# A change to a kernel

A Trainium2 kernel in Tile for eight cores. Each change is traced through the code before it is run; then its result is given, and at the end why.

## The inputs

From the reference program:

~~~python
D_MODEL = 1024
BATCH = 1
SEQ = 256
DEPTH = 1
N_META = 16
D_SSM = D_MODEL // 2
SSM_GROUP = 16
N_SSM_GROUPS = D_SSM // SSM_GROUP
SSM_STATE = 64
D_CONV = D_MODEL // 2
CONV_WIDTH = 31
N_EXPERTS = 32
TOP_K = 4
D_EXPERT = D_MODEL
SWIGLU_LIMIT = 7.0
SWIGLU_ALPHA = 1.702
RMS_EPS = 1e-6
LN_EPS = 1e-5
DT_MIN = 1e-3
DT_MAX = 1e-1
D_IN_PROJ = D_SSM + 2 * D_CONV + 2 * D_MODEL
kernel_name = "hybrid_s5_conformer_moe_block"
~~~

## The kernel

This version passes the check below. Parts that the changes do not touch are left out, as marked.

~~~python
import math
from concourse import mybir
import concourse.bass as bass
BF = mybir.dt.bfloat16
F32 = mybir.dt.float32
U32 = mybir.dt.uint32
ACT = mybir.ActivationFunctionType
ALU = mybir.AluOpType
CORES = ("core_a", "core_b", "hbm")
GROUPS = [list(range(8))]
SYNC = mybir.DependencyInfo(mybir.DependencyClass.Sync, mybir.DependencyReason.DATA)
D = 1024
NM = 16
T = 272
RMS_EPS = 1e-6
LN_EPS = 1e-5
DEPTH = 4
SBUF_BYTES = 206 * 1024
class Arena:
    def __init__(self, pool):
        self.pool, self.live = pool, []
    def __call__(self, shape, dt, name, a=0, b=99, at=None):
# ... lines 23 to 34 left out
        t = self.pool.tile(shape, dt, name=name, offset=off)
# ... lines 36 to 51 left out
def kernel(tc, ins, outs):
    with tc.sbuf_pool(name="arena", bufs=1) as pool:
        _kernel(tc, ins, outs, Arena(pool))
def _kernel(tc, ins, outs, al):
    nc = tc.nc
    V, A, G, P, S = nc.vector, nc.scalar, nc.gpsimd, nc.tensor, nc.sync
    mm = P.matmul
    TT = G.tensor_tensor
    TS = G.tensor_scalar
    pid = nc.partition_id()
    X = mybir.AxisListType.X
# ... lines 63 to 65 left out
    def ps(shape, name, tag, dt=F32):
        return mps.tile(shape, dt, name=name, tag=tag, bufs=1 if tag == "v" else 2)
# ... lines 68 to 80 left out
    wg = al([128, 8, 64], BF, "wg", 0, 2)
    wga = al([128, 8, 128], BF, "wga", 0, 4)
    wgb = al([128, 8, 128], BF, "wgb", 0, 4)
    craw = al([64, 2, 64], BF, "craw", 0, 3)
    dsk = al([128, 1], BF, "dsk", 0, 3)
# ... lines 86 to 99 left out
    bdn = al([4, D], BF, "bdn")
    warm = al([128, 4], F32, "warm")
    V.memset(warm[:], 0.0)
    A.activation(out=warm[:, 0:1], in_=warm[:, 1:2], func=ACT.Exp)
    A.dma_start(out=aim_b[:], in_=ins["ssm_a_im"][0].rearrange("(s b) p -> (b p) s", s=2))
    A.dma_start(out=are_b[:], in_=ins["ssm_a_re"][0].rearrange("(s b) p -> (b p) s", s=2))
    A.dma_start(out=xm[:], in_=ins["meta_tokens"][:, :])
    G.dma_start(out=gmix[:], in_=ins["norm_mix_g"][0].rearrange("(p k) -> p k", p=128))
    G.dma_start(out=xm8[:], in_=ins["meta_tokens"][:, :].rearrange("t (a n) -> (t a) n", a=8))
# ... lines 109 to 125 left out
    gup, dnp, pieces, slot = {}, {}, [], {}
    def wload(t, src):
        d = S.dma_start(out=t, in_=src)
        if len(pieces) >= DEPTH:
            tc.add_manual_dep(d.ins, pieces[-DEPTH].ins.name, SYNC, reason="stream depth")
        pieces.append(d)
    def load_expert(e, a):
        i = 0
        def piece(name):
            nonlocal i
            t = al([128, 2, 512], BF, name, a + i // 8 * 2 if a else 0, 99, at=slot.get((e - 3, i)))
            slot[e, i] = al.last
            i += 1
            return t
# ... lines 140 to 155 left out
    def load_all(e, a):
        for _ in load_expert(e, a):
            pass
    small = [
# ... lines 160 to 164 left out
        None,
        (wga[:], win[:, :, bass.ds(pid * 128 + 1536, 128)]),
        (wgb[:], win[:, :, bass.ds(pid * 128 + 2560, 128)]),
        (lng[:], ins["conv_ln_g"][0].rearrange("(p k) -> p k", p=128)),
        (lnb[:], ins["conv_ln_b"][0].rearrange("(p k) -> p k", p=128)),
# ... lines 170 to 196 left out
    ET = mybir.EngineType
# ... lines 198 to 203 left out
def _mixer(tc, e):
    nc, al, ps, ins = (e[n] for n in "nc al ps ins".split())
    V, A, G, P, mm, TT, TS, X = (e[n] for n in "V A G P mm TT TS X".split())
    mps = e["mps"]
    warm = e["warm"]
    (xt, xm, xm8, aim_b, are_b, ldt_b, gmix, bre, bim, wvu, wg, wga, wgb, craw, dsk, dwb, dwr, lng, lnb, grow, wlin,
     wgat, wcnv, wout, xo, rw_b, gfp, rb_b, cA, yA) = (e[n] for n in (
         "xt xm xm8 aim_b are_b ldt_b gmix bre bim wvu wg wga wgb craw dsk dwb dwr lng lnb grow wlin "
         "wgat wcnv wout xo rw_b gfp rb_b cA yA").split())
    def sm(name, b=3, n=2):
        return al([128, n], F32, name, 0, b)
# ... lines 215 to 220 left out
    wu = mps.tile([128, 302], F32, name="wu")
    def busy(n):
        for _ in range(n):
            mm(wu[:, 0:256], ones[:], onesb[:], start=True, stop=True)
# ... lines 225 to 231 left out
        G.affine_select(out=t[:], in_=t[:], pattern=[[-1, 128]], compare_op=ALU.is_equal, fill=0.0,
                        base=0, channel_multiplier=1)
    G.dma_start(out=bre[:], in_=ins["ssm_b_re"][0].rearrange("(s b) p h -> (b p) s h", s=2))
    G.dma_start(out=bim[:], in_=ins["ssm_b_im"][0].rearrange("(s b) p h -> (b p) s h", s=2))
# ... lines 236 to 253 left out
    V.tensor_reduce(out=s16[:], in_=identf[:].rearrange("p (t a) -> p t a", a=8), op=ALU.add, axis=X)
# ... lines 255 to 258 left out
        V.tensor_reduce(out=bcol[:], in_=identf[:].rearrange("p (e a) -> p a e", a=32)[:, 0:2], op=ALU.add, axis=X)
        V.tensor_reduce(out=sel[:, 0:16], in_=identf[:].rearrange("p (r a) -> p a r", a=16), op=ALU.add, axis=X)
    id2 = al([128, 64], BF, "id2", 0, 2)
    V.tensor_add(id2[:], ident[:, 0:64], ident[:, 64:128])
    V.tensor_scalar(out=id2[:], in0=id2[:], scalar1=0.5, scalar2=None, op0=ALU.mult)
    nident = al([128, 128], BF, "nident", 0, 3)
    V.tensor_scalar(out=nident[:], in0=identf[:], scalar1=-1.0, scalar2=None, op0=ALU.mult)
    dt_, lamh, th, tnh, thr, tmp2, phi, decay, em1, om = (
        sm(n) for n in ("dt_", "lamh", "th", "tnh", "thr", "tmp2", "phi", "decay", "em1", "om"))
    MAGIC = 12582912.0
    C1 = 6.28125
    C2 = 2 * math.pi - C1
    TURN = 6.28318
    A.activation(out=dt_[:], in_=ldt_b[:], func=ACT.Exp)
    A.activation(out=warm[:, 0:1], in_=warm[:, 1:2], func=ACT.Silu)
    V.tensor_tensor(out=th[:], in0=aim_b[:], in1=dt_[:], op=ALU.mult)
    V.tensor_scalar(out=tmp2[:], in0=th[:], scalar1=1.0 / (2 * math.pi), scalar2=MAGIC, op0=ALU.mult, op1=ALU.add)
    V.tensor_scalar(out=tmp2[:], in0=tmp2[:], scalar1=-MAGIC, scalar2=None, op0=ALU.add)
    V.scalar_tensor_tensor(out=thr[:], in0=tmp2[:], scalar=-C1, in1=th[:], op0=ALU.mult, op1=ALU.add)
    V.scalar_tensor_tensor(out=thr[:], in0=tmp2[:], scalar=-C2, in1=thr[:], op0=ALU.mult, op1=ALU.add)
    V.tensor_scalar(out=thr[:], in0=thr[:], scalar1=3.1415925, scalar2=-3.1415925, op0=ALU.min, op1=ALU.max)
    V.tensor_scalar(out=phi[:], in0=thr[:], scalar1=1.0 / (2 * math.pi), scalar2=None, op0=ALU.mult)
    V.tensor_tensor(out=lamh[:], in0=are_b[:], in1=dt_[:], op=ALU.mult)
    sth, shf = sm("sth"), sm("shf")
    A.activation(out=sth[:], in_=thr[:], func=ACT.Sin)
    A.activation(out=shf[:], in_=thr[:], func=ACT.Sin, scale=0.5)
    A.activation(out=tnh[:], in_=lamh[:], func=ACT.Tanh, scale=0.5)
    ang = al([128, 2, T], F32, "ang", 0, 2)
    frc = al([128, 2, T], F32, "frc", 0, 2)
    for s in range(2):
        V.tensor_scalar(out=ang[:, s], in0=iota_t[:], scalar1=phi[:, s:s + 1], scalar2=None, op0=ALU.mult)
    jk = al([128, D], BF, "jk", 0, 1)
    jk2 = al([128, D], BF, "jk2", 0, 1)
    A.activation(out=jk[:], in_=xt[:, 0], func=ACT.Square, scale=1.0 / 32, accum_out=ss[:, 0:1])
    V.scalar_tensor_tensor(out=jk2[:], in0=xt[:, 1], scalar=1.0 / D, in1=xt[:, 1], op0=ALU.mult, op1=ALU.mult,
                           accum_out=ss[:, 1:2])
    sm8 = sm("sm8", 1, 1)
    V.scalar_tensor_tensor(out=jk2[:, 0:128], in0=xm8[:], scalar=1.0 / D, in1=xm8[:], op0=ALU.mult, op1=ALU.mult,
                           accum_out=sm8[:])
    gmf = al([128, 8], F32, "gmf", 0, 1)
    G.tensor_copy(gmf[:], gmix[:])
    bx = al([128, 2, 2, 4, 16], BF, "bx", 0, 2)
    for c, b in ((0, bre), (1, bim)):
        G.tensor_tensor(out=bx[:, c], in0=b[:].unsqueeze(2).to_broadcast([128, 2, 4, 16]),
                        in1=mskB[:].unsqueeze(3).to_broadcast([128, 2, 4, 16]), op=ALU.mult)
    rs = sm("rs", 1, 3)
    hT = al([128, 8, T], BF, "hT", 0, 4)
    zvu = ps([128, T], "zvu", "z")
    zg = ps([64, T], "zg", "z")
    pts = {}
    def transpose(k):
        pts[k] = pt = ps([128, T], "pt", "tp", BF)
        for j in range(2):
            P.transpose(pt[:, 16 + 128 * j:144 + 128 * j], xt[:, j, k::8], ident[:])
        P.transpose(pt[:, 0:16], xm[:, k::8], ident[0:16, 0:16])
    def evac(k):
        if k % 2:
            A.activation(out=hT[:, k], in_=pts[k][:], func=ACT.Copy, scale=gmf[:, k:k + 1])
        else:
            V.tensor_scalar(out=hT[:, k], in0=pts[k][:], scalar1=gmf[:, k:k + 1], scalar2=None, op0=ALU.mult)
    def project(k):
        mm(zvu[:], wvu[:, k], hT[:, k], start=(k == 0), stop=(k == 7))
        mm(zg[:], wg[:, k], hT[:, k], start=(k == 0), stop=(k == 7))
    transpose(0)
    transpose(1)
    pss = ps([16, 1], "pss", "v")
    mm(pss[:], s16[:], sm8[:], start=True, stop=True)
    V.tensor_copy(ss[0:16, 2:3], pss[:])
    V.tensor_scalar(out=rs[:], in0=ss[:], scalar1=RMS_EPS, scalar2=None, op0=ALU.add)
    TT(out=rs[:], in0=rs[:], in1=nhalf[:], op=ALU.pow)
    nr, ni, q1, q2, q3, q4, den, ar, ai, cr, ci = (
# ... lines 330 to 342 left out
    for s in range(2):
        V.tensor_scalar(out=frc[:, s], in0=ang[:, s], scalar1=MAGIC, scalar2=None, op0=ALU.add)
        V.scalar_tensor_tensor(out=frc[:, s], in0=frc[:, s], scalar=-MAGIC, in1=ang[:, s], op0=ALU.add,
                               op1=ALU.subtract)
    A.activation(out=sinT[:], in_=frc[:], func=ACT.Sin, scale=-TURN)
    A.activation(out=ang[:], in_=frc[:], func=ACT.Abs)
    project(1)
    pb = ps([128, 2, 2, 128], "pb", "bu", BF)
# ... lines 351 to 357 left out
    evac(5)
    A.activation(out=cosT[:], in_=ang[:], func=ACT.Sin, scale=-TURN, bias=hpi[:])
    btl = al([128, 2, 2, 128], BF, "btl", 0, 3)
    A.copy(out=btl[64:128], in_=pb[64:128])
    project(3)
    pd = ps([128, 16], "pd", "bu", BF)
# ... lines 364 to 369 left out
        V.tensor_scalar(out=dgx[:, 16 + 128 * j:144 + 128 * j], in0=identf[:], scalar1=rs[:, j:j + 1], scalar2=None,
                        op0=ALU.mult)
    V.tensor_scalar(out=dgx[0:16, 0:16], in0=identf[0:16, 0:16], scalar1=rs[0:16, 2:3], scalar2=None, op0=ALU.mult)
# ... lines 373 to 378 left out
    evac(7)
    A.copy(out=cT[:], in_=pc[:])
    dwp = al([128, 16], BF, "dwp", 0, 2)
    V.tensor_copy(dwp[:], pd[:])
    dg = al([128, 16, 64], BF, "dg", 0, 3)
    G.tensor_tensor(out=dg[:], in0=id2[:].unsqueeze(1).to_broadcast([128, 16, 64]),
                    in1=dwp[:].unsqueeze(2).to_broadcast([128, 16, 64]), op=ALU.mult)
    V.tensor_scalar(out=om[:], in0=tnh[:], scalar1=-0.5, scalar2=0.5, op0=ALU.mult, op1=ALU.add)
    V.reciprocal(out=om[:], in_=om[:])
    V.reciprocal(out=den[:], in_=den[:])
    V.tensor_mul(em1[:], tnh[:], om[:])
    V.tensor_scalar(out=decay[:], in0=em1[:], scalar1=1.0, scalar2=None, op0=ALU.add)
    V.scalar_tensor_tensor(out=nr[:], in0=shf[:], scalar=-2.0, in1=shf[:], op0=ALU.mult, op1=ALU.mult)
    dskf, dwbf = sm("dskf", 3, 1), sm("dwbf", 3, 1)
    G.tensor_copy(dskf[64:128, :], dsk[64:128, :])
    G.tensor_copy(dwbf[0:64], dwb[:])
    TT(out=ar[:], in0=are_b[:], in1=den[:], op=ALU.mult)
    TT(out=ai[:], in0=aim_b[:], in1=den[:], op=ALU.mult)
    TT(out=nr[:], in0=decay[:], in1=nr[:], op=ALU.mult)
    TT(out=ni[:], in0=decay[:], in1=sth[:], op=ALU.mult)
    TT(out=nr[:], in0=nr[:], in1=em1[:], op=ALU.add)
    TT(out=q2[:], in0=ni[:], in1=ai[:], op=ALU.mult)
    TT(out=q1[:], in0=nr[:], in1=ar[:], op=ALU.mult)
    TT(out=q3[:], in0=ni[:], in1=ar[:], op=ALU.mult)
    TT(out=q4[:], in0=nr[:], in1=ai[:], op=ALU.mult)
    TT(out=cr[:], in0=q1[:], in1=q2[:], op=ALU.add)
    TT(out=ci[:], in0=q3[:], in1=q4[:], op=ALU.subtract)
    ctl = al([128, 3, 2, 64], BF, "ctl", 0, 3)
    ctt = al([128, 4, 2, 64], F32, "ctt", 1, 3)
    cm = al([128, 2, 2, 4], F32, "cm", 1, 3)
    for i, t in ((0, cr), (1, ci)):
        TT(out=cm[:, i], in0=mskB[:], in1=t[:].unsqueeze(2).to_broadcast([128, 2, 4]), op=ALU.mult)
    def cmul(o, c, i):
        TT(out=ctt[:, o].rearrange("p s (g h) -> p s g h", g=4),
           in0=cT[:, c].rearrange("p (g h) -> p g h", g=4).unsqueeze(1).to_broadcast([128, 2, 4, 16]),
           in1=cm[:, i].unsqueeze(3).to_broadcast([128, 2, 4, 16]), op=ALU.mult)
    cmul(0, 0, 0)
    cmul(1, 1, 1)
    TT(out=ctl[:, 0], in0=ctt[:, 0], in1=ctt[:, 1], op=ALU.subtract)
    TT(out=ctl[:, 1], in0=ctt[:, 1], in1=ctt[:, 0], op=ALU.subtract)
    cmul(2, 0, 1)
    cmul(3, 1, 0)
    TT(out=ctt[:, 2], in0=ctt[:, 2], in1=ctt[:, 3], op=ALU.add)
    TS(out=ctl[:, 2], in0=ctt[:, 2], scalar1=-1.0, scalar2=None, op0=ALU.mult)
    project(5)
    prs = ps([128, T], "prs", "v")
    mm(prs[:, 16:272], onesf[:], dgx[:, 16:272], start=True, stop=True)
    mm(prs[:, 0:16], onesf[0:16], dgx[0:16, 0:16], start=True, stop=True)
    project(6)
    project(7)
    rsb = al([128, T], F32, "rsb", 1, 4)
    A.copy(out=rsb[:], in_=prs[:])
    vu = al([128, T], BF, "vu", 2, 3)
    zgs = al([64, T], F32, "zgs", 2, 3)
    sg = al([64, T], F32, "sg", 2, 3)
    bs = al([128, 2, 2, T], BF, "bs", 2, 3)
    V.tensor_mul(zgs[:], zg[:], rsb[0:64])
    V.tensor_mul(vu[64:128], zvu[64:128], rsb[64:128])
    A.activation(out=sg[:], in_=zgs[:], func=ACT.Tanh, scale=0.5)
    zz = ps([128, 2, 256], "zz", "v")
    for i, w in ((0, wga), (1, wgb)):
        for k in range(8):
            mm(zz[:, i], w[:, k], hT[:, k, NM:T], start=(k == 0), stop=(k == 7))
    pbu = {}
    for c in range(2):
        for s in range(2):
            pbu[c, s] = p = ps([128, T], "pbu", "tp" if c else "bu")
            mm(p[:], btl[64:128, c, s, :], vu[64:128, :], start=True, stop=True)
    V.scalar_tensor_tensor(out=sg[:], in0=sg[:], scalar=1.0, in1=rsb[0:64], op0=ALU.add, op1=ALU.mult)
    V.tensor_tensor(out=c2[0:64, 30:302], in0=zvu[0:64, :], in1=sg[:], op=ALU.mult)
    V.tensor_copy(c2[64:128, 29:301], c2[0:64, 30:302])
    for c in range(2):
        for s in range(2):
            A.copy(out=bs[:, c, s], in_=pbu[c, s][:])
    sga = al([128, 256], F32, "sga", 3, 5)
    sgb = al([128, 256], F32, "sgb", 3, 5)
    for i, o in ((0, sga), (1, sgb)):
        V.tensor_mul(o[:], zz[:, i], rsb[:, NM:T])
        A.activation(out=o[:], in_=o[:], func=ACT.Tanh, scale=0.5)
    tb = al([128, 4, 2, T], BF, "tb", 3, 3)
    wr = al([128, 2, T], BF, "wr", 3, 3)
    wi = al([128, 2, T], BF, "wi", 3, 3)
    V.tensor_mul(tb[:, 0], bs[:, 0], cosT[:])
    V.tensor_mul(tb[:, 3], bs[:, 0], sinT[:])
    dgd = al([128, 64], BF, "dgd", 0, 3)
    V.tensor_scalar(out=dgd[64:128, :], in0=identf[64:128, 64:128], scalar1=dskf[64:128, :], scalar2=None,
                    op0=ALU.mult)
    V.tensor_mul(tb[:, 1], bs[:, 1], sinT[:])
    V.tensor_mul(tb[:, 2], bs[:, 1], cosT[:])
    V.tensor_scalar(out=sga[:], in0=sga[:], scalar1=0.25, scalar2=0.25, op0=ALU.mult, op1=ALU.add)
    V.tensor_scalar(out=sgb[:], in0=sgb[:], scalar1=0.5, scalar2=0.5, op0=ALU.mult, op1=ALU.add)
    pvs = {}
    def rotate(i, s):
        pvs[i, s] = p = ps([128, T], "pvs", "bu")
        mm(p[:], ident[:], tb[:, 2 * i, s], start=True, stop=False)
        mm(p[:], (nident if i else ident)[:], tb[:, 2 * i + 1, s], start=False, stop=True)
    def scan(i, s):
        V.tensor_tensor_scan(out=(wi if i else wr)[:, s], data0=decay[:, s:s + 1].to_broadcast([128, T]),
                             data1=pvs[i, s][:], initial=0.0, op0=ALU.mult, op1=ALU.add)
    busy(6)
    cps = ps([64, 256], "cps", "z")
    for j in range(16):
        mm(cps[:], dg[:, j, :], c2[:, 16 + 2 * j:272 + 2 * j], start=(j == 0), stop=(j == 15))
    exc = al([64, 256], BF, "exc", 3, 4)
    A.activation(out=exc[:], in_=cps[:], func=ACT.Identity, bias=dwbf[0:64])
    pat = dict(repeat="R (a k) f -> S (R a) k f", sizes={"k": 4})
    i1 = ex1.remote_dma_broadcast_einops(cA[:], exc[:], remote_sem=ex1.sems[0], **pat)
    A.activation(out=warm[:, 0:1], in_=warm[:, 1:2], func=ACT.Gelu)
    rotate(0, 0)
    rotate(1, 0)
    scan(0, 0)
    scan(1, 0)
    rotate(0, 1)
    pr = al([128, 4, 2, 256], BF, "pr", 3, 3)
    yps = ps([128, 256], "yps", "v")
    mm(yps[64:128, :], dgd[64:128, :], vu[64:128, NM:T], start=True, stop=False)
    def back(i, s, last=False):
        c, w, tr = ((0, wr, cosT), (1, wi, sinT), (2, wr, sinT), (2, wi, cosT))[i]
        V.tensor_mul(pr[:, i, s], w[:, s, NM:T], tr[:, s, NM:T])
        return lambda: mm(yps[64:128, :], ctl[:, c, s, :], pr[:, i, s, :], start=False, stop=last)
    lngf, lnbf = sm("lngf", 4, 4), sm("lnbf", 4, 4)
    G.tensor_copy(lngf[:], lng[:])
    G.tensor_copy(lnbf[:], lnb[:])
    scan(0, 1)
    rotate(1, 1)
    todo = [back(i, 0) for i in range(4)]
    scan(1, 1)
    todo += [back(0, 1), back(2, 1)]
    for f in todo:
        f()
    todo = [back(1, 1), back(3, 1, True)]
    for f in todo:
        f()
    exy = al([128, 256], BF, "exy", 3, 4)
    A.activation(out=exy[64:128], in_=yps[64:128], func=ACT.Gelu)
    A.activation(out=warm[:, 0:1], in_=warm[:, 1:2], func=ACT.Silu)
    ex1.wait_inc(ex1.sems[0], i1, acquire=[cA[:]])
    cc1.__exit__(None, None, None)
    cc2 = tc.collective(replica_groups=GROUPS, shared_outs=[yA[:]], sems=1)
    ex2 = cc2.__enter__()
    i2 = ex2.remote_dma_broadcast_einops(yA[:], exy[64:128], remote_sem=ex2.sems[0], **pat)
    rwf = al([128, 8, 32], F32, "rwf", 3, 4)
    rwh = al([128, 2, 8, 32], BF, "rwh", 3, 5)
    pm = ps([128, 256], "pm", "tp")
    for k in range(4):
        mm(pm[:], avg[:], cA[:, k], start=(k == 0), stop=(k == 3))
    cen = al([128, 4, 256], F32, "cen", 4, 5)
    sq = al([128, 4, 256], BF, "sq", 4, 4)
    for k in range(4):
        V.tensor_tensor(out=cen[:, k], in0=cA[:, k], in1=pm[:], op=ALU.subtract)
        A.activation(out=sq[:, k], in_=cen[:, k], func=ACT.Square)
    pwT = ps([128, 8, 128], "pwT", "bu", BF)
    for k in range(8):
        P.transpose(pwT[:, k, :], wout[:, k::8], ident[:])
    gffn = al([64, D], BF, "gffn", 4, 7)
    gfin = al([64, D], BF, "gfin", 4, 11)
    pgb = {}
    for h in range(2):
        pgb[h] = ps([64, 512], "pgb", "z")
        mm(pgb[h][:], ones[0:1, 0:64], grow[:, 0, 512 * h:512 * h + 512], start=True, stop=True)
    busy(4)
    pv = ps([128, 2], "pv", "tp")
    for j in range(2):
        for k in range(4):
            mm(pv[:, j:j + 1], sq[:, k, 128 * j:128 * j + 128], avg[:, 0:1], start=(k == 0), stop=(k == 3))
    lr = sm("lr", 4, 2)
    V.tensor_scalar(out=lr[:], in0=pv[:], scalar1=LN_EPS, scalar2=None, op0=ALU.add)
    TT(out=lr[:], in0=lr[:], in1=nhalf[:, 0:2], op=ALU.pow)
    woT = al([128, 8, 128], BF, "woT", 3, 4)
    A.copy(out=woT[:], in_=pwT[:])
    for h in range(2):
        A.copy(out=gffn[:, 512 * h:512 * h + 512], in_=pgb[h][:])
    pxo = ps([128, 8, 64], "pxo", "bu", BF)
    for k in range(8):
        P.transpose(pxo[:, k, :], xo[:, k::8], ident[0:64, 0:64])
    xoT = al([128, 8, 64], BF, "xoT", 3, 5)
    V.tensor_copy(xoT[:], pxo[:])
    busy(6)
    dgl = al([128, 256], F32, "dgl", 4, 4)
    for j in range(2):
        V.tensor_scalar(out=dgl[:, 128 * j:128 * j + 128], in0=identf[:], scalar1=lr[:, j:j + 1], scalar2=None,
                        op0=ALU.mult)
    plr = ps([128, 256], "plr", "tp")
    mm(plr[:], onesf[:], dgl[:], start=True, stop=True)
    cb = al([128, 4, 256], BF, "cb", 4, 5)
    for k in range(4):
        V.tensor_tensor(out=cen[:, k], in0=cen[:, k], in1=plr[:], op=ALU.mult)
    def silu(k):
        A.activation(out=cb[:, k], in_=cen[:, k], func=ACT.Silu, scale=lngf[:, k:k + 1], bias=lnbf[:, k:k + 1])
    silu(0)
    silu(1)
    ex2.wait_inc(ex2.sems[0], i2, acquire=[yA[:]])
    cc2.__exit__(None, None, None)
    rx2 = al([128, 2, D + 64], BF, "rx2", 4, 6)
    cc3 = tc.collective(replica_groups=GROUPS, shared_outs=[rx2[:]], sems=1)
    ex3 = cc3.__enter__()
    G.tensor_tensor(out=rwf[:], in0=rw_b[:], in1=gfp[:].unsqueeze(2).to_broadcast([128, 8, 32]), op=ALU.mult)
    G.tensor_copy(rwh[:, 0], rwf[:])
    G.tensor_tensor(out=rwh[:, 1], in0=rwf[:], in1=rwh[:, 0], op=ALU.subtract)
    pa2 = ps([128, 256], "pa2", "z")
    pa1 = ps([128, 256], "pa1", "z")
# ... lines 580 to 582 left out
    sa2 = al([128, 256], F32, "sa2", 5, 5)
    A.activation(out=sa2[:], in_=pa2[:], func=ACT.Tanh, scale=0.5)
    silu(2)
    silu(3)
# ... lines 587 to 598 left out
    w2 = al([128, 2, 32], BF, "w2", 4, 5)
    V.scalar_tensor_tensor(out=sa2[:], in0=sa2[:], scalar=1.0, in1=sga[:], op0=ALU.add, op1=ALU.mult)
    V.tensor_mul(ma[:], pa1[:], sa2[:])
    V.tensor_copy(w2[:, 0], pw2[:])
    V.tensor_tensor(out=w2[:, 1], in0=pw2[:], in1=w2[:, 0], op=ALU.subtract)
    ps2 = al([128, 2, D + 64], BF, "ps2", 5, 6)
    pos_, pll = {}, ps([128, 2, 32], "pll", "v")
    for j in range(2):
        tj = slice(128 * j, 128 * j + 128)
        V.tensor_mul(mb[:, tj], pyb[:, tj], sgb[:, tj])
        V.tensor_add(mrg[:, tj], ma[:, tj], mb[:, tj])
        for h in range(2):
            pos_[j, h] = po = ps([128, 512], "po", "z" if h else "bu")
            mm(po[:], mrg[:, tj], wout[:, 512 * h:512 * h + 512], start=True, stop=True)
        for i in range(2):
            mm(pll[:, j], mrg[:, tj], w2[:, i], start=(i == 0), stop=(i == 1))
    for j in range(2):
        A.copy(out=ps2[:, j, 512:1024], in_=pos_[j, 1][:])
        V.tensor_copy(ps2[:, j, 0:512], pos_[j, 0][:])
    V.tensor_copy(ps2[:, :, D:D + 32], pll[:])
    V.tensor_tensor(out=ps2[:, :, D + 32:D + 64], in0=pll[:], in1=ps2[:, :, D:D + 32], op=ALU.subtract)
    i3 = ex3.remote_dma_broadcast_einops(rx2[:], ps2[:], remote_sem=ex3.sems[0],
                                         rearrange="R (S a) j f -> S (R a) j f")
    A.activation(out=warm[:, 0:1], in_=warm[:, 1:2], func=ACT.Sigmoid)
    pxl = ps([64, 32], "pxl", "tp")
    for k in range(8):
        for i in range(2):
            mm(pxl[:], xoT[:, k], rwh[:, i, k], start=(k + i == 0), stop=(k == 7 and i == 1))
    xlg = al([64, 32], F32, "xlg", 4, 7)
    V.tensor_copy(xlg[:], pxl[:])
    for h in range(2):
        pgb[h] = ps([64, 512], "pgb", "z")
        mm(pgb[h][:], ones[0:1, 0:64], grow[:, 1, 512 * h:512 * h + 512], start=True, stop=True)
        A.copy(out=gfin[:, 512 * h:512 * h + 512], in_=pgb[h][:])
    bsel = al([128, 3, 128], BF, "bsel")
    G.tensor_copy(bsel[:, 0].rearrange("p (a b) -> p a b", a=2), bcol[:].unsqueeze(2).to_broadcast([128, 2, 64]))
    G.tensor_copy(bsel[:, 1:3], bcol[:].unsqueeze(2).to_broadcast([128, 2, 128]))
    rb = al([64, 32], F32, "rb", 4, 7)
    G.tensor_copy(rb[:], rb_b[:])
    m8b = al([64, 8], F32, "m8b", 3, 7)
    G.memset(m8b[:], 3.0e38)
    iota_d = al([128, 128], BF, "iota_d", 3, 99)
    G.iota(iota_d[:].rearrange("p (a b) -> p a b", a=2), pattern=[[0, 2], [1, 64]], base=0, channel_multiplier=0,
           allow_small_or_imprecise_dtypes=True)
    iota_c = al([128, 128], BF, "iota_c", 3, 99)
    G.iota(iota_c[:], pattern=[[1, 128]], base=0, channel_multiplier=0, allow_small_or_imprecise_dtypes=True)
    ustr = al([128, 128], BF, "ustr", 3, 99)
    G.memset(ustr[:], 1.0)
    G.affine_select(out=ustr[:], in_=ustr[:], pattern=[[1, 128]], compare_op=ALU.is_gt, fill=0.0,
                    base=0, channel_multiplier=-1)
    ex3.wait_inc(ex3.sems[0], i3, acquire=[rx2[:]])
    cc3.__exit__(None, None, None)
    hx = al([128, 2, D], BF, "hx", 4, 10)
    cx = al([128, 2, 34], BF, "cx", 4, 8)
    cc4 = tc.collective(replica_groups=GROUPS, shared_outs=[hx[:], cx[:]], sems=2)
    ex4 = cc4.__enter__()
    h2 = al([64, D], F32, "h2", 6, 99)
    hg = al([64, D], BF, "hg", 6, 7)
    s2 = al([64, 2], F32, "s2", 6, 7)
    jk3 = al([64, D], BF, "jk3", 6, 6)
    lg = al([64, 32], F32, "lg", 7, 7)
    s2r = al([64, 1], F32, "s2r", 6, 7)
    phs = []
    for h in range(2):
        ph = ps([64, 512], "ph", "bu")
        mm(ph[:], ident[0:64, 0:64], xo[:, 512 * h:512 * h + 512], start=True, stop=False)
        phs.append(ph)
    busy(10)
    pl = ps([64, 32], "pl", "tp")
    for h in range(2):
        hh = slice(512 * h, 512 * h + 512)
        for j in range(2):
            mm(phs[h][32 * j:32 * j + 32, :], sel[:], rx2[:, j, hh], start=False, stop=True)
        A.activation(out=jk3[:, hh], in_=phs[h][:], func=ACT.Square, scale=1.0 / 32, accum_out=s2[:, h:h + 1])
    for j in range(2):
        for i in range(2):
            mm(pl[32 * j:32 * j + 32, :], sel[:], rx2[:, j, D + 32 * i:D + 32 * i + 32], start=(i == 0), stop=(i == 1))
    V.tensor_mul(hg[:, 0:512], phs[0][:], gffn[:, 0:512])
    V.tensor_add(lg[:], pl[:], xlg[:])
    V.tensor_scalar(out=s2r[:], in0=s2[:, 0:1], scalar1=s2[:, 1:2], scalar2=RMS_EPS, op0=ALU.add, op1=ALU.add)
    TT(out=s2r[:], in0=s2r[:], in1=nhalf[0:64, 0:1], op=ALU.pow)
    V.tensor_mul(hg[:, 512:1024], phs[1][:], gffn[:, 512:1024])
    ia = ib = 0
    for j in range(2):
        ia += ex4.remote_dma_broadcast_einops(hx[:, j, :], hg[32 * j:32 * j + 16, :], remote_sem=ex4.sems[0],
                                              repeat="R a f -> S (R a) f")
    V.scalar_tensor_tensor(out=lg[:], in0=lg[:], scalar=s2r[:], in1=rb[:], op0=ALU.mult, op1=ALU.add)
    m8 = al([64, 8], F32, "m8", 7, 7)
    V.max(out=m8[:], in_=lg[:])
    e2 = al([64, 32], F32, "e2", 7, 7)
    A.activation(out=e2[:], in_=lg[:], func=ACT.Sigmoid, scale=-1.0, bias=m8[:, 0:1])
    V.tensor_copy(m8b[:, 0:4], m8[:, 0:4])
    lgr = al([64, 32], F32, "lgr", 7, 7)
    V.match_replace(out=lgr[:], in_to_replace=m8b[:], in_values=lg[:], imm_value=-3.0e38)
    V.tensor_scalar(out=lgr[:], in0=lgr[:], scalar1=-2.0e38, scalar2=None, op0=ALU.is_le)
    V.reciprocal(out=e2[:], in_=e2[:])
    es = al([64, 1], F32, "es", 7, 7)
    V.scalar_tensor_tensor(out=e2[:], in0=e2[:], scalar=-1.0, in1=lgr[:], op0=ALU.add, op1=ALU.mult,
                           accum_out=es[:])
    V.reciprocal(out=es[:], in_=es[:])
    cs = al([64, 34], BF, "cs", 7, 7)
    G.tensor_copy(cs[:, 32:34], s2r[:].to_broadcast([64, 2]))
    V.tensor_scalar(out=cs[:, 0:32], in0=e2[:], scalar1=es[:], scalar2=None, op0=ALU.mult)
    for h in range(2):
        A.copy(out=h2[:, 512 * h:512 * h + 512], in_=phs[h][:])
    for j in range(2):
        ib += ex4.remote_dma_broadcast_einops(cx[:, j, :], cs[32 * j:32 * j + 16, :], remote_sem=ex4.sems[1],
                                              repeat="R a f -> S (R a) f")
    ex4.wait_inc(ex4.sems[0], ia, acquire=[hx[:]])
    ex4.wait_inc(ex4.sems[1], ib, acquire=[cx[:]])
    cc4.__exit__(None, None, None)
    return {n: v for n, v in locals().items() if n in (
        "hx cx ustr ones iota_d iota_c ident bsel sel h2 gfin nhalf".split())}
def _experts(tc, ins, outs, al, qs, env):
    nc = tc.nc
    V, A, G, P, S = nc.vector, nc.scalar, nc.gpsimd, nc.tensor, nc.sync
    mm = P.matmul
    TT = G.tensor_tensor
    (pid, hx, cx, ustr, ones, iota_d, iota_c, ident, bdn, bgr, bsel, sel, h2, gfin, nhalf, gup, dnp, load_all, load_expert) = (env[n] for n in (
         "pid hx cx ustr ones iota_d iota_c ident bdn bgr bsel sel h2 gfin nhalf gup dnp load_all load_expert").split())
    load_all(2, 4)
    ET = mybir.EngineType
    WORK = (ET.PE, ET.Activation, ET.DVE, ET.SP)
    BY_HAND = {ET.PE, ET.Activation, ET.DVE, ET.Pool}
    class Ring:
        def __init__(self, n, shape, dt, name):
            self.t, self.i = [al(shape, dt, f"{name}{i}", 8, 99) for i in range(n)], 0
        def __call__(self):
            self.i += 1
            return self.t[self.i % len(self.t)]
    cw = al([128, 2, 4], F32, "cw", 8, 99)
    s2c = al([128, 2], F32, "s2c", 8, 99)
    mk = al([128, 2, 4], BF, "mk", 8, 99)
    pos = al([128, 8], F32, "pos", 8, 99)
    pos128 = al([128, 8], F32, "pos128", 8, 99)
    pos64 = al([128, 8], F32, "pos64", 8, 99)
    cnt = al([1, 5], mybir.dt.int32, "cnt", 8, 99)
    cntf = al([1, 5], F32, "cntf", 8, 99)
    cwb = al([128, 2, 4], BF, "cwb", 8, 99)
    cwT = al([4, 2, 128], BF, "cwT", 8, 99)
    r_smt = Ring(2, [128, 2, 128], BF, "smt")
    r_scm = Ring(2, [128, 2, 128], BF, "scm")
    r_gt = Ring(2, [128, 512], BF, "gt")
    r_ut = Ring(2, [128, 512], BF, "ut")
    r_sg = Ring(2, [128, 512], BF, "sgm")
    r_act = Ring(2, [128, 512], BF, "act")
    r_yt = Ring(2, [128, 512], BF, "yt")
    main = [Ring(2, [128, 8, 64], BF, "xT"), Ring(3, [128, 2, 128], BF, "sct"), Ring(2, [128, 4, 128], BF, "aT")]
    over = [Ring(1, [128, 8, 64], BF, "xTo"), Ring(1, [128, 2, 128], BF, "scto"), Ring(1, [128, 4, 128], BF, "aTo")]
    zrow = al([1, 128], BF, "zrow", 8, 99)
    o_smt, o_scm = al([128, 2, 128], BF, "o_smt", 8, 99), al([128, 2, 128], BF, "o_scm", 8, 99)
    o_tiles = [o_smt, o_scm] + [al([128, 512], BF, f"o_{n}", 8, 99) for n in "gt sg ut act yt".split()]
    rest = [Ring(1, [128, 8, 128], BF, "xTr"), Ring(1, [128, 2, 128], BF, "sctr"),
            Ring(1, [128, 2, 4, 128], BF, "aTr")]
    ot = [[qs.tile([128, 512], F32, name=f"ot{j}{h}") for h in range(2)] for j in range(2)]
    class Round:
        def __init__(self, e, ps, ring, weights=None):
            self.e, self.ps = e, ps
            self.gup, self.dnp = weights or (gup, dnp)
            self.xT, self.sct, self.aT = ring[0](), ring[1](), ring[2]()
            self.smt, self.scm = o_smt, o_scm
            self.act, self.yt, self.gt = {}, {}, {}
        def onehot(self):
            e = self.e
            for j in range(2):
                q = j * 4 + e
                V.tensor_scalar(out=self.smt[:, j], in0=iota_c[:], scalar1=self.ps[:, q:q + 1],
                                scalar2=s2c[:, j:j + 1], op0=ALU.is_equal, op1=ALU.mult)
        def weigh(self):
            e = self.e
            for j in range(2):
                q = j * 4 + e
                V.tensor_scalar(out=self.scm[:, j], in0=iota_c[:], scalar1=self.ps[:, q:q + 1],
                                scalar2=cw[:, j, e:e + 1], op0=ALU.is_equal, op1=ALU.mult)
        def gather(self, g):
            px = qs.tile([128, 4, 128], F32, name="px", tag="y")
            for k in range(4):
                for j in range(2):
                    mm(px[:, k], hx[:, j, 128 * (g * 4 + k):128 * (g * 4 + k) + 128], self.smt[:, j],
                       start=(j == 0), stop=(j == 1))
            A.copy(out=self.xT[:, 4 * g:4 * g + 4], in_=px[:])
        def weigh_t(self):
            pst = qs.tile([128, 2, 128], BF, name="pst", tag="t")
            for j in range(2):
                P.transpose(pst[:, j, :], self.scm[:, j], ident[:])
            V.tensor_copy(self.sct[:], pst[:])
        def gu(self, b, h):
            e = self.e
            p = qs.tile([128, 512], F32, name="pu" if h else "pg", tag="u" if h else "g")
            mm(p[:], bsel[32 * e:32 * e + 2, 1 + b, :], bgr[32 * e:32 * e + 2, h, :], start=True, stop=False)
            for k in range(8):
                mm(p[:], self.xT[:, k, :], self.gup[e, b, h, k // 2][:, k % 2, :], start=False, stop=(k == 7))
            return p
        def gate(self, b):
            pg = self.gu(b, 0)
            gt, sgm = self.gt[b] = r_gt(), r_sg()
            V.tensor_scalar(out=gt[:], in0=pg[:], scalar1=7.0, scalar2=None, op0=ALU.min)
            A.activation(out=sgm[:], in_=gt[:], func=ACT.Sigmoid, scale=1.702)
        def up(self, b):
            pu = self.gu(b, 1)
            gt, sgm = self.gt[b]
            ut, act = r_ut(), r_act()
            self.act[b] = act
            V.tensor_mul(gt[:], gt[:], sgm[:])
            V.tensor_scalar(out=ut[:], in0=pu[:], scalar1=7.0, scalar2=-7.0, op0=ALU.min, op1=ALU.max)
            V.scalar_tensor_tensor(out=act[:], in0=ut[:], scalar=1.0, in1=gt[:], op0=ALU.add, op1=ALU.mult)
        def turn(self, b):
            pt = qs.tile([128, 4, 128], BF, name="pt", tag="t")
            for q in range(4):
                P.transpose(pt[:, q, :], self.act[b][:, 128 * q:128 * q + 128], ident[:])
            V.tensor_copy(self.aT[:, b], pt[:])
        def down(self, h):
            py = qs.tile([128, 512], F32, name="py", tag="t" if h else "y")
            self.yt[h] = yt = r_yt()
            for m in range(8):
                mm(py[:], self.aT[:, m // 4, m % 4, :], self.dnp[self.e, h, m // 2][:, m % 2, :],
                   start=(m == 0), stop=(m == 7))
            A.copy(out=yt[:], in_=py[:])
        def scatter(self, h, last=False):
            for j in range(2):
                mm(ot[j][h][:], self.sct[:, j, :], self.yt[h][:], start=False, stop=last)
    class Half:
        def __init__(self, e, ps, ring):
            self.e, self.ps = e, ps
            self.xT, self.sct, self.aT = ring[0](), ring[1](), ring[2]()
            self.smt, self.scm, self.gt, self.sgm, self.ut, self.act, self.yt = (
                [r() for r in (r_smt, r_scm, r_gt, r_sg, r_ut, r_act, r_yt)] if ring is main else o_tiles)
        def onehot(self):
            e = self.e
            for j in range(2):
                q = j * 4 + e
                V.tensor_scalar(out=self.smt[:, j, 0:64], in0=iota_c[:, 0:64], scalar1=self.ps[:, q:q + 1],
                                scalar2=s2c[:, j:j + 1], op0=ALU.is_equal, op1=ALU.mult)
        def weigh(self):
            e = self.e
            for j in range(2):
                q = j * 4 + e
                V.tensor_scalar(out=self.scm[:, j], in0=iota_d[:], scalar1=self.ps[:, q:q + 1],
                                scalar2=cw[:, j, e:e + 1], op0=ALU.is_equal, op1=ALU.mult)
        def gather(self):
            px = qs.tile([128, 8, 64], F32, name="px", tag="y")
            for k in range(8):
                for j in range(2):
                    mm(px[:, k], hx[:, j, 128 * k:128 * k + 128], self.smt[:, j, 0:64], start=(j == 0), stop=(j == 1))
            A.copy(out=self.xT[:], in_=px[:])
        def weigh_t(self):
            pst = qs.tile([128, 2, 128], BF, name="pst", tag="t")
            for j in range(2):
                P.transpose(pst[:, j, :], self.scm[:, j], ident[:])
            V.tensor_copy(self.sct[:], pst[:])
        def gu(self, h):
            e = self.e
            p = qs.tile([128, 512], F32, name="pu" if h else "pg", tag="u" if h else "g")
            mm(p[:], bsel[32 * e:32 * e + 2, 0, :], bgr[32 * e:32 * e + 2, h, :], start=True, stop=False)
            for q in range(4):
                for k in (2 * q, 2 * q + 1):
                    for f in range(2):
                        mm(p[64 * f:64 * f + 64, :], self.xT[:, k, :], gup[e, f, h, q][:, k % 2, :],
                           start=False, stop=(k == 7))
            return p
        def gate(self):
            pg = self.gu(0)
            V.tensor_scalar(out=self.gt[:], in0=pg[:], scalar1=7.0, scalar2=None, op0=ALU.min)
            A.activation(out=self.sgm[:], in_=self.gt[:], func=ACT.Sigmoid, scale=1.702)
        def mulg(self):
            V.tensor_mul(self.gt[:], self.gt[:], self.sgm[:])
        def up(self):
            pu = self.gu(1)
            ut = self.ut
            V.tensor_scalar(out=ut[:], in0=pu[:], scalar1=7.0, scalar2=-7.0, op0=ALU.min, op1=ALU.max)
            V.scalar_tensor_tensor(out=self.act[:], in0=ut[:], scalar=1.0, in1=self.gt[:], op0=ALU.add, op1=ALU.mult)
        def turn(self):
            pt = qs.tile([128, 4, 128], BF, name="pt", tag="t")
            for q in range(4):
                P.transpose(pt[:, q, :], self.act[:, 128 * q:128 * q + 128], ident[:])
            V.tensor_copy(self.aT[:], pt[:])
        def down(self):
            py = qs.tile([128, 512], F32, name="py", tag="y")
            for m in range(8):
                for h in range(2):
                    mm(py[64 * h:64 * h + 64, :], self.aT[:, m % 4, 64 * (m // 4):64 * (m // 4) + 64],
                       dnp[self.e, h, m // 2][:, m % 2, :], start=(m == 0), stop=(m == 7))
            A.copy(out=self.yt[:], in_=py[:])
        def scatter(self, last=False):
            for h in range(2):
                b = slice(64 * h, 64 * h + 64)
                for j in range(2):
                    mm(ot[j][h][:], self.sct[b, j, :], self.yt[b, :], start=False, stop=last)
    def beyond128(e, weights=None):
# ... lines 888 to 893 left out
        for b in range(2):
            r.gate(b)
            r.up(b)
        for b in range(2):
            r.turn(b)
# ... lines 899 to 902 left out
    with tc.manual_schedule(engines=BY_HAND):
        V.tensor_copy(cw[:], cx[:, :, bass.ds(pid * 4, 4)])
        V.tensor_scalar(out=mk[:], in0=cw[:], scalar1=0.0, scalar2=None, op0=ALU.is_gt)
        pp = qs.tile([128, 12], F32, name="pp", tag="y")
# ... lines 907 to 911 left out
        V.tensor_scalar(out=pos[:], in0=mk[:].rearrange("p j e -> p (j e)"), scalar1=-4096.0, scalar2=4096.0,
                        op0=ALU.mult, op1=ALU.add)
        V.tensor_copy(s2c[:], cx[:, :, 32])
        V.tensor_add(pos[:], pos[:], pp[:, 0:8])
        V.tensor_copy(cntf[:, 0:4], pp[0:1, 8:12])
        r0, r1, r2, r3 = rounds
        r0.onehot()
        r0.gather()
# ... lines 920 to 925 left out
        V.tensor_reduce(out=cntf[:, 4:5], in_=cntf[:, 0:4], op=ALU.max, axis=mybir.AxisListType.X)
        V.tensor_copy(cnt[:, 4:5], cntf[:, 4:5])
        V.memset(zrow[:], 0.0)
        V.tensor_scalar(out=pos64[:], in0=pos[:], scalar1=-64.0, scalar2=None, op0=ALU.add)
        V.tensor_scalar(out=pos128[:], in0=pos[:], scalar1=-128.0, scalar2=None, op0=ALU.add)
        r0.gate()
        pcw = qs.tile([4, 2, 128], BF, name="pcw", tag="t")
# ... lines 933 to 935 left out
        r0.mulg()
        r0.up()
        r1.gather()
        r1.weigh_t()
        for j in range(2):
            for h in range(2):
                mm(ot[j][h][:], cwT[:, j, :], bdn[:, 512 * h:512 * h + 512], start=True, stop=False)
        r1.gate()
        r0.turn()
        r1.mulg()
        r1.up()
        r0.down()
        r2.onehot()
        r2.weigh()
    cv = [nc.values_load(cnt[0:1, e:e + 1], engines=WORK, min_val=0, max_val=256) for e in range(5)]
    def first(o):
        o.onehot()
        o.weigh()
        o.gather()
        o.weigh_t()
    with tc.If(cv[0] > 64) as br:
        with tc.manual_schedule(engines=BY_HAND):
            o = Half(0, pos64, over)
            first(o)
            r0.scatter()
            o.gate()
            r1.turn()
            o.mulg()
            o.up()
            r1.down()
            r2.gather()
            r2.weigh_t()
            o.turn()
            r1.scatter()
            o.down()
            r2.gate()
            r2.mulg()
            o.scatter()
    with br.Else():
        with tc.manual_schedule(engines=BY_HAND):
            r2.gather()
            r2.weigh_t()
            r1.turn()
            r0.scatter()
            r2.gate()
            r1.down()
            r2.mulg()
            r1.scatter()
    load_all(3, 0)
    with tc.manual_schedule(engines=BY_HAND):
        r2.up()
        r3.onehot()
        r3.weigh()
        r3.gather()
        r3.weigh_t()
    with tc.If(cv[1] > 64) as br:
        with tc.manual_schedule(engines=BY_HAND):
            o = Half(1, pos64, over)
            first(o)
            o.gate()
            r2.turn()
            o.mulg()
            o.up()
            r2.down()
            o.turn()
            r2.scatter()
            o.down()
            r3.gate()
            r3.mulg()
            o.scatter()
    with br.Else():
        with tc.manual_schedule(engines=BY_HAND):
            r2.turn()
            r3.gate()
            r3.mulg()
            r2.down()
            r2.scatter()
    with tc.If(cv[2] > 64) as br:
        with tc.manual_schedule(engines=BY_HAND):
            o = Half(2, pos64, over)
            first(o)
            o.gate()
            o.mulg()
            o.up()
            r3.up()
            o.turn()
            o.down()
            o.scatter()
    with br.Else():
        with tc.manual_schedule(engines=BY_HAND):
            r3.up()
    with tc.If(cv[3] > 64) as br:
        with tc.manual_schedule(engines=BY_HAND):
            o = Half(3, pos64, over)
            first(o)
            o.gate()
            r3.turn()
            o.mulg()
            o.up()
            r3.down()
            o.turn()
            r3.scatter()
            o.down()
# ... lines 1039 to 1045 left out
    H = [slice(0, 512), slice(512, 1024)]
    for j in range(2):
        for h in range(2):
            mm(ot[j][h][:, 0:2], zrow[:], zrow[:, 0:2], start=False, stop=True)
    for h in range(2):
        A.copy(out=ps4[:, 0, H[h]], in_=ot[0][h][:])
        V.tensor_copy(ps4[:, 1, H[h]], ot[1][h][:])
    with tc.If(cv[4] > 128):
        for j in range(2):
            for h in range(2):
                mm(ot[j][h][:], ident[:], ps4[:, j, H[h]], start=True, stop=False)
        for e in (1, 2, 3):
            with tc.If(cv[e] > 128):
                beyond128(e)
        with tc.If(cv[0] > 128):
            for h in range(2):
                for f in range(2):
                    for q in range(4):
                        c0 = h * 1024 + f * 512
                        S.dma_start(out=gup[1, f, h, q][:], in_=ins["w_gate_up"][0, 0].rearrange(
                            "(k p) n -> p k n", p=128)[:, 2 * q:2 * q + 2, c0:c0 + 512])
            for h in range(2):
                for q in range(4):
                    S.dma_start(out=dnp[1, h, q][:], in_=ins["w_down"][0, 0].rearrange(
                        "(k p) n -> p k n", p=128)[:, 2 * q:2 * q + 2, 512 * h:512 * h + 512])
            beyond128(0, ({(0,) + k[1:]: t for k, t in gup.items() if k[0] == 1},
                          {(0,) + k[1:]: t for k, t in dnp.items() if k[0] == 1}))
        for j in range(2):
            for h in range(2):
                mm(ot[j][h][:, 0:2], zrow[:], zrow[:, 0:2], start=False, stop=True)
                V.tensor_copy(ps4[:, j, H[h]], ot[j][h][:])
    rx4 = al([128, 2, D], BF, "rx4", 10, 11)
    h3 = al([64, D], F32, "h3", 11, 11)
    s3 = al([64, 2], F32, "s3", 11, 11)
    jk4 = al([64, D], BF, "jk4", 11, 11)
    s3r = al([64, 1], F32, "s3r", 11, 11)
    fo = al([64, D], BF, "fo", 11, 11)
    fx = al([128, 2, D], BF, "fx", 10, 11)
    with tc.manual_schedule(engines=BY_HAND):
        with tc.collective(replica_groups=GROUPS, shared_outs=[rx4[:]], sems=2) as cc:
            inc = []
            for h in range(2):
                inc.append(cc.remote_dma_broadcast_einops(rx4[:, :, H[h]], ps4[:, :, H[h]], remote_sem=cc.sems[h],
                                                          rearrange="R (S a) j f -> S (R a) j f"))
            for h in range(2):
                cc.wait_inc(cc.sems[h], inc[h], acquire=[rx4[:, :, H[h]]])
                ph = qs.tile([64, 512], F32, name="ph4", tag="gu"[h])
                for j in range(2):
                    mm(ph[32 * j:32 * j + 32, :], sel[:], rx4[:, j, H[h]], start=True, stop=True)
                V.tensor_add(h3[:, H[h]], ph[:], h2[:, H[h]])
                A.activation(out=jk4[:, H[h]], in_=h3[:, H[h]], func=ACT.Square, scale=1.0 / 32,
                             accum_out=s3[:, h:h + 1])
                V.tensor_mul(h3[:, H[h]], h3[:, H[h]], gfin[:, H[h]])
        V.tensor_scalar(out=s3r[:], in0=s3[:, 0:1], scalar1=s3[:, 1:2], scalar2=RMS_EPS, op0=ALU.add, op1=ALU.add)
        TT(out=s3r[:], in0=s3r[:], in1=nhalf[0:64, 0:1], op=ALU.pow)
        with tc.collective(replica_groups=GROUPS, shared_outs=[fx[:]], sems=2) as cc:
            A.activation(out=fo[:, H[0]], in_=h3[:, H[0]], func=ACT.Copy, scale=s3r[:])
            V.tensor_scalar(out=fo[:, H[1]], in0=h3[:, H[1]], scalar1=s3r[:], scalar2=None, op0=ALU.mult)
            inc = [0, 0]
            for h in range(2):
                for j in range(2):
                    inc[h] += cc.remote_dma_broadcast_einops(fx[:, j, H[h]], fo[32 * j:32 * j + 16, H[h]],
                                                             remote_sem=cc.sems[h], repeat="R a f -> S (R a) f")
            for h in range(2):
                cc.wait_inc(cc.sems[h], inc[h], acquire=[fx[:, :, H[h]]])
    for h in range(2):
        S.dma_start(out=outs[0][0].rearrange("(j p) d -> p j d", j=2)[:, :, H[h]], in_=fx[:, :, H[h]])
~~~

## The check

Each version is built for the chip and then run in the instruction-level simulator with its race detector on. The run must end, and the outputs must be finite and agree with the reference within bounds. A version can fail by a data race, a semaphore race, a deadlock, NaN or inf, wrong values, a read of memory that it has not written, or a refusal by the build. The simulator fills memory that was never written with NaN and refuses most reads of bytes that still belong to an earlier tile. Tile gives a tile its slot at its first write; tiles of one tag take their slots in the order in which the code first writes them, while other ready work may be reordered; a deadlock over slots is found when the kernel is built.

## Change 1, to the kernel above

~~~diff
--- before.py
+++ after.py
@@ -436,9 +436,10 @@
     V.tensor_mul(vu[64:128], zvu[64:128], rsb[64:128])
     A.activation(out=sg[:], in_=zgs[:], func=ACT.Tanh, scale=0.5)
     zz = ps([128, 2, 256], "zz", "v")
-    for i, w in ((0, wga), (1, wgb)):
+    def gates(i):
         for k in range(8):
-            mm(zz[:, i], w[:, k], hT[:, k, NM:T], start=(k == 0), stop=(k == 7))
+            mm(zz[:, i], (wga, wgb)[i][:, k], hT[:, k, NM:T], start=(k == 0), stop=(k == 7))
+    gates(0)
     pbu = {}
     for c in range(2):
         for s in range(2):
@@ -452,9 +453,6 @@
             A.copy(out=bs[:, c, s], in_=pbu[c, s][:])
     sga = al([128, 256], F32, "sga", 3, 5)
     sgb = al([128, 256], F32, "sgb", 3, 5)
-    for i, o in ((0, sga), (1, sgb)):
-        V.tensor_mul(o[:], zz[:, i], rsb[:, NM:T])
-        A.activation(out=o[:], in_=o[:], func=ACT.Tanh, scale=0.5)
     tb = al([128, 4, 2, T], BF, "tb", 3, 3)
     wr = al([128, 2, T], BF, "wr", 3, 3)
     wi = al([128, 2, T], BF, "wi", 3, 3)
@@ -465,8 +463,6 @@
                     op0=ALU.mult)
     V.tensor_mul(tb[:, 1], bs[:, 1], sinT[:])
     V.tensor_mul(tb[:, 2], bs[:, 1], cosT[:])
-    V.tensor_scalar(out=sga[:], in0=sga[:], scalar1=0.25, scalar2=0.25, op0=ALU.mult, op1=ALU.add)
-    V.tensor_scalar(out=sgb[:], in0=sgb[:], scalar1=0.5, scalar2=0.5, op0=ALU.mult, op1=ALU.add)
     pvs = {}
     def rotate(i, s):
         pvs[i, s] = p = ps([128, T], "pvs", "bu")
@@ -483,12 +479,16 @@
     A.activation(out=exc[:], in_=cps[:], func=ACT.Identity, bias=dwbf[0:64])
     pat = dict(repeat="R (a k) f -> S (R a) k f", sizes={"k": 4})
     i1 = ex1.remote_dma_broadcast_einops(cA[:], exc[:], remote_sem=ex1.sems[0], **pat)
-    A.activation(out=warm[:, 0:1], in_=warm[:, 1:2], func=ACT.Gelu)
     rotate(0, 0)
     rotate(1, 0)
+    gates(1)
     scan(0, 0)
     scan(1, 0)
     rotate(0, 1)
+    for i, o in ((0, sga), (1, sgb)):
+        V.tensor_mul(o[:], zz[:, i], rsb[:, NM:T])
+        A.activation(out=o[:], in_=o[:], func=ACT.Tanh, scale=0.5)
+    A.activation(out=warm[:, 0:1], in_=warm[:, 1:2], func=ACT.Gelu)
     pr = al([128, 4, 2, 256], BF, "pr", 3, 3)
     yps = ps([128, 256], "yps", "v")
     mm(yps[64:128, :], dgd[64:128, :], vu[64:128, NM:T], start=True, stop=False)
@@ -511,7 +511,6 @@
         f()
     exy = al([128, 256], BF, "exy", 3, 4)
     A.activation(out=exy[64:128], in_=yps[64:128], func=ACT.Gelu)
-    A.activation(out=warm[:, 0:1], in_=warm[:, 1:2], func=ACT.Silu)
     ex1.wait_inc(ex1.sems[0], i1, acquire=[cA[:]])
     cc1.__exit__(None, None, None)
     cc2 = tc.collective(replica_groups=GROUPS, shared_outs=[yA[:]], sems=1)
@@ -527,6 +526,9 @@
     for k in range(4):
         V.tensor_tensor(out=cen[:, k], in0=cA[:, k], in1=pm[:], op=ALU.subtract)
         A.activation(out=sq[:, k], in_=cen[:, k], func=ACT.Square)
+    A.activation(out=warm[:, 0:1], in_=warm[:, 1:2], func=ACT.Silu)
+    V.tensor_scalar(out=sga[:], in0=sga[:], scalar1=0.25, scalar2=0.25, op0=ALU.mult, op1=ALU.add)
+    V.tensor_scalar(out=sgb[:], in0=sgb[:], scalar1=0.5, scalar2=0.5, op0=ALU.mult, op1=ALU.add)
     pwT = ps([128, 8, 128], "pwT", "bu", BF)
     for k in range(8):
         P.transpose(pwT[:, k, :], wout[:, k::8], ident[:])
@@ -655,7 +657,7 @@
     h2 = al([64, D], F32, "h2", 6, 99)
     hg = al([64, D], BF, "hg", 6, 7)
     s2 = al([64, 2], F32, "s2", 6, 7)
-    jk3 = al([64, D], BF, "jk3", 6, 6)
+    jk3 = al([64, D], BF, "jk3", 6, 7)
     lg = al([64, 32], F32, "lg", 7, 7)
     s2r = al([64, 1], F32, "s2r", 6, 7)
     phs = []
@@ -669,14 +671,18 @@
         hh = slice(512 * h, 512 * h + 512)
         for j in range(2):
             mm(phs[h][32 * j:32 * j + 32, :], sel[:], rx2[:, j, hh], start=False, stop=True)
-        A.activation(out=jk3[:, hh], in_=phs[h][:], func=ACT.Square, scale=1.0 / 32, accum_out=s2[:, h:h + 1])
+        if h == 0:
+            A.activation(out=jk3[:, hh], in_=phs[h][:], func=ACT.Square, scale=1.0 / 32, accum_out=s2[:, h:h + 1])
     for j in range(2):
         for i in range(2):
             mm(pl[32 * j:32 * j + 32, :], sel[:], rx2[:, j, D + 32 * i:D + 32 * i + 32], start=(i == 0), stop=(i == 1))
-    V.tensor_mul(hg[:, 0:512], phs[0][:], gffn[:, 0:512])
+    A.copy(out=h2[:, 512:1024], in_=phs[1][:])
     V.tensor_add(lg[:], pl[:], xlg[:])
+    V.scalar_tensor_tensor(out=jk3[:, 512:1024], in0=h2[:, 512:1024], scalar=1.0 / D, in1=h2[:, 512:1024],
+                           op0=ALU.mult, op1=ALU.mult, accum_out=s2[:, 1:2])
     V.tensor_scalar(out=s2r[:], in0=s2[:, 0:1], scalar1=s2[:, 1:2], scalar2=RMS_EPS, op0=ALU.add, op1=ALU.add)
     TT(out=s2r[:], in0=s2r[:], in1=nhalf[0:64, 0:1], op=ALU.pow)
+    V.tensor_mul(hg[:, 0:512], phs[0][:], gffn[:, 0:512])
     V.tensor_mul(hg[:, 512:1024], phs[1][:], gffn[:, 512:1024])
     ia = ib = 0
     for j in range(2):
@@ -699,8 +705,7 @@
     cs = al([64, 34], BF, "cs", 7, 7)
     G.tensor_copy(cs[:, 32:34], s2r[:].to_broadcast([64, 2]))
     V.tensor_scalar(out=cs[:, 0:32], in0=e2[:], scalar1=es[:], scalar2=None, op0=ALU.mult)
-    for h in range(2):
-        A.copy(out=h2[:, 512 * h:512 * h + 512], in_=phs[h][:])
+    A.copy(out=h2[:, 0:512], in_=phs[0][:])
     for j in range(2):
         ib += ex4.remote_dma_broadcast_einops(cx[:, j, :], cs[32 * j:32 * j + 16, :], remote_sem=ex4.sems[1],
                                               repeat="R a f -> S (R a) f")
@@ -983,9 +988,9 @@
             r1.scatter()
     load_all(3, 0)
     with tc.manual_schedule(engines=BY_HAND):
-        r2.up()
         r3.onehot()
         r3.weigh()
+        r2.up()
         r3.gather()
         r3.weigh_t()
     with tc.If(cv[1] > 64) as br:
@@ -1095,8 +1100,9 @@
                 V.tensor_add(h3[:, H[h]], ph[:], h2[:, H[h]])
                 A.activation(out=jk4[:, H[h]], in_=h3[:, H[h]], func=ACT.Square, scale=1.0 / 32,
                              accum_out=s3[:, h:h + 1])
-                V.tensor_mul(h3[:, H[h]], h3[:, H[h]], gfin[:, H[h]])
-        V.tensor_scalar(out=s3r[:], in0=s3[:, 0:1], scalar1=s3[:, 1:2], scalar2=RMS_EPS, op0=ALU.add, op1=ALU.add)
+        V.tensor_mul(h3[:, H[0]], h3[:, H[0]], gfin[:, H[0]])
+        G.tensor_scalar(out=s3r[:], in0=s3[:, 0:1], scalar1=s3[:, 1:2], scalar2=RMS_EPS, op0=ALU.add, op1=ALU.add)
+        V.tensor_mul(h3[:, H[1]], h3[:, H[1]], gfin[:, H[1]])
         TT(out=s3r[:], in0=s3r[:], in1=nhalf[0:64, 0:1], op=ALU.pow)
         with tc.collective(replica_groups=GROUPS, shared_outs=[fx[:]], sems=2) as cc:
             A.activation(out=fo[:, H[0]], in_=h3[:, H[0]], func=ACT.Copy, scale=s3r[:])
~~~

### Trace

1. Hunks in order.
- a: the `zz` loop becomes `gates(i)`; `gates(0)` stays. PSUM tag "v", one slot.
- b, c: the `sga`/`sgb` multiply, Tanh and scaling leave their place.
- d: `gates(1)` goes after `rotate(1, 0)`; the multiplies and Tanh go after `rotate(0, 1)`, and the Gelu warm-up follows them.
- e, f: the Silu warm-up and the two scalings go after the `sq` loop.
- g: the `jk3` window changes from 6..6 to 6..7.
- h: the h=1 square moves to Vector, reading `h2[:, 512:1024]`, which is copied early; `hg[:, 0:512]` is formed later.
- i: the late copy covers only `h2[:, 0:512]`.
- j: `r3.onehot`/`r3.weigh` precede `r2.up`.
- k: the `h3` by `gfin` multiplies leave the collective; the `s3r` add moves to GpSimd.

2. Does splitting `zz` spoil accumulation? `[128, 2, 256]` F32 is 2048 bytes, one bank. `gates(0)` runs k=0 (start), k=1 to 6, k=7 (stop) on columns 0..255; `gates(1)` does the same on 256..511. The start at k=0 of `gates(1)` clears the written bits of the whole bank, as the Trainium skill's PSUM page states, but leaves the data. Group 0 has had its k=7 matmul by then in code order, and no later matmul adds to columns 0..255. Matmuls complete in program order on the TensorEngine, so the sum stands. The matmuls placed between, `pbu`, `busy`, `cps` and `rotate`, write other tiles, hence other banks.

3. Is there a bank conflict between a Vector read of `zz[:, 0]` and `gates(1)` writing `zz[:, 1]`? Both multiplies, `V.tensor_mul(o[:], zz[:, i], rsb[:, NM:T])`, now come after `gates(1)` in the code. Same-bank accesses of two engines within a tensor are serialised by the tracker, so the read for i=0 waits for the k=7 matmul of i=1. No conflict follows.

4. Can the single "v" slot lock? Around `zz` the order of first writes is `prs`, `zz`, `yps`. `zz` is last read by the two multiplies, and `yps` is first written by `mm(yps[64:128, :], ...)` below them. Vector reaches the multiplies after `scan(0, 0)` and `scan(1, 0)`, which need `rotate(0, 0)` and `rotate(1, 0)`. `gates(1)` needs only `wgb`, `hT` and the slot already held. `rotate(0, 1)` takes a "bu" slot freed by `scan(0, 0)`. None of these waits on `yps`, so the chain runs one way.

5. Are the operands of the later uses still alive? `gates(1)` sits beside tiles of window 3. `hT` is 0..4, `wgb` 0..4, `rsb` 1..4 and `sga`/`sgb` 3..5. The first tile of window 4 in the printed order is `cen`, below all the reads of `hT` and `rsb`; the scalings sit among window 4 tiles and touch only `sga`/`sgb`, whose readers are the `sa2` line and the `mb` line, both later. Each of those two tiles still gets multiply, Tanh and scaling once, in that order. The packing code in `__call__` is partly left out; the stated windows cover every moved access.

6. Do the warm-ups matter? They write `warm[:, 0:1]` from `warm[:, 1:2]`, which the memset covers, and nothing printed takes a result from `warm`. They choose activation tables early; a needed load is inserted before any activation regardless. Only time changes.

7. Hunk h, trip h=0: two matmuls of 32 rows into `phs[0]`, then the Scalar square gives `s2[:, 0:1]`. Trip h=1: matmuls only. Then `A.copy(out=h2[:, 512:1024], in_=phs[1][:])` writes the F32 half, and Vector computes h2·(1/1024)·h2 summed into `s2[:, 1:2]`. The former value was (x/32)² summed, the same 1/1024. Both columns of `s2` have a writer before the `s2r` add. The Vector operands are `[64, 512]` in SBUF from one start partition, and the form matches the `jk2` lines with `accum_out`. Legal and equal.

8. Could `jk3` be overwritten by `lg`, window 7..7, which is now written before the second half of `jk3`? With the old window 6..6 the two could share bytes. The new `jk3 = al([64, D], BF, "jk3", 6, 7)` removes that. The added occupation is 2048 bytes per partition in window 7 alone; the total cannot be formed from the printed lines, and the growth is small.

9. Is the earlier first write of `h2` (6..99) safe? Tiles ending at 5, such as `xoT` and `rwh`, are last read by the `pxl` matmuls, before `rx2` arrives; `cb`, `sga` and `w2` end sooner. So any bytes `h2` inherits can be free. The two copies cover columns 512..1023 and 0..511, the whole of `h2`. `phs[1]` is afterwards read by the `hg` multiply, `phs[0]` by its multiply and the last copy; no later "bu" tile comes between in the mixer. `hg` is complete in both halves before the `hx` broadcasts, and `gffn` lives through 7.

10. Hunk j: `r_smt` and `r_scm` have two buffers, so `r3` plausibly shares them with `r1`; the line making `rounds` is left out. `r1.gather` and `r1.weigh_t` read them in the earlier block, ahead of the new writes. `r2.up` uses `ut`, `act`, `gt`, `sgm`, disjoint from `smt`/`scm`. TensorE order remains `gu(1)` of r2, gather, transpose. Vector does the one-hots first, which await only finished TensorE reads, then takes `pu`. There is no cycle and no changed PSUM tag order.

11. Hunk k: in trips h=0 and h=1, Scalar reads `h3[:, H[h]]` for the square before Vector scales that half in place; the write-after-read is tracked. H[0] and H[1] are each multiplied once, before `fo` reads them. The GpSimd add takes `s3[:, 0:1]` and pointer `s3[:, 1:2]`, F32 in SBUF, and no PSUM. Could the Pool-to-Pool chain into the power op go stale? Both work on partitions 0..63 of `[64, 1]`, so each core reads what it wrote itself, the hazard the GPSIMD page warns of being across cores; Tile adds its dependency on `s3r` too. Pool order is the `rx4` collective, add, power, next collective: the add waits on Scalar's two squares, which wait on the first collective only. The Trainium skill does not say whether GpSimd takes a pointer scalar in this op, a small remaining doubt.

12. Weighing: no fault was found. The riskiest new access is the Vector write of `jk3[:, 512:1024]` after `lg` is live, closed by the widened window 6..7; next is the delayed reading of `zz`, closed by both multiplies preceding `yps` in the code. The forecast is that the version passes.

Verdict before the run: it passes the check (chance of passing: 88 in 100).

### Result

The version passed the check.

## Why change 1 passed

A near version deadlocked:

~~~text
concourse.bass_interp.DeadlockException: Deadlock detected!
Tile lg_872 (needed by I-899, InstTensorTensor from kernel.py::680) is waiting for a slot of tag 'offset=6176 bytes=128 bufs=1 align_bytes=32' of pool 'arena' (bufs=1); live tiles on the bytes of that tag's free slots: jk3_871.
Tile g3_0_0_2_1543 (needed by I-1544, InstDMACopy from kernel.py::128) is waiting for a slot of tag 'offset=38656 bytes=2048 bufs=1 align_bytes=32' of pool 'arena' (bufs=1); all of that tag's slots are held by g0_0_0_2_172.
[cut]
~~~

From that version to this one:

~~~diff
--- before.py
+++ after.py
@@ -658,5 +658,5 @@
     hg = al([64, D], BF, "hg", 6, 7)
     s2 = al([64, 2], F32, "s2", 6, 7)
-    jk3 = al([64, D], BF, "jk3", 6, 6)
+    jk3 = al([64, D], BF, "jk3", 6, 7)
     lg = al([64, 32], F32, "lg", 7, 7)
     s2r = al([64, 1], F32, "s2r", 6, 7)
~~~

The place that could most easily have broken is `jk3`. Change 1 turns the h=1 square into a Vector `scalar_tensor_tensor` into `jk3[:, 512:1024]`, placed after `V.tensor_add(lg[:], pl[:], xlg[:])`. `jk3` is now still in use when `lg`, of window 7 to 7, gets its first write. `jk3 = al([64, D], BF, "jk3", 6, 7)` gives the two tiles different bytes.

The near version differs only there, with `6, 6`. Its message names the pair: `lg_872`, needed by I-899, waits for 128 bytes at offset 6176, and the live tile on them is `jk3_871`. 128 bytes is one `[64, 32]` F32 row of `lg`. `jk3` can be released only after its last accessor, the Vector square that the code puts behind the `lg` add. Likely that square was held behind the waiting add; the message is cut and does not name it. The `g3_0_0_2_1543` wait is likely a consequence.

In the kernel before the change `6, 6` was safe because both Scalar squares preceded the `lg` add. The rule comes from the code and the message: when a tile's last use comes after the first write of a tile from a later window, both on one engine whose order `manual_schedule` fixes, its declared window must reach that later one, unless the two have different bytes anyway.

The late `zz` reads hold because both multiplies precede `yps`, the next "v" tile.

The trace in hindsight. Step 8 decided it: `lg` is written before the second half of `jk3`, and "The new `jk3 = al([64, D], BF, "jk3", 6, 7)` removes that". Its 2048 bytes recount correctly (1024 elements of 2 bytes). It asked about overwriting; the near run shows a deadlock at build.

One detail of step 10 is false, without harm: it lists `sgm` among the tiles of `r2.up`, but `up` of `Half` reads `pu`, `ut` and `gt` and writes `ut` and `act`; `sgm` is read by `mulg`, which has already run for `r2`.

Step 10 rested on the left-out line that makes `rounds` ("plausibly shares"), and step 5 on windows whose packing is partly left out. Step 11's doubt about a pointer scalar on GpSimd is settled for the build and the simulator; no chip run is shown. Step 8's uncounted space total is settled too: the build placed every tile.

To carry over. When a change moves a tile's last access behind the first write of a tile from a later window, check that its declared window was extended to that later one. Otherwise the later tile can be given its bytes and wait for a release that comes after it in the code.
